# A change to a kernel

A Trainium2 kernel in raw Bass. Each change is traced through the code before it is run; then its result is given, and at the end why.

## The inputs

From the reference program:

~~~python
D_MODEL = 1024
BATCH = 1
SEQ = 256
DEPTH = 2
BRANCH_WIDTH = 512
N_BRANCHES = 3
SWA_Q_HEADS = 8
SWA_KV_HEADS = 2
SWA_GROUP = SWA_Q_HEADS // SWA_KV_HEADS
SWA_HEAD_DIM = BRANCH_WIDTH // SWA_Q_HEADS
WINDOW = 128
N_BUCKETS = 32
MAX_DISTANCE = 128
CONV_CHANNELS = BRANCH_WIDTH
CONV_WIDTH = 31
MLA_HEADS = 8
MLA_Q_RANK = 256
MLA_KV_RANK = 128
MLA_NOPE_DIM = 64
MLA_ROPE_DIM = 32
MLA_V_DIM = BRANCH_WIDTH // MLA_HEADS
ROPE_THETA = 10000.0
Q_BLOCK = 128
D_FF = 4 * D_MODEL
EPS = 1e-6
NEG_INF = -1e30
IN_SPLIT_SIZES = (
    SWA_Q_HEADS * SWA_HEAD_DIM,
    SWA_KV_HEADS * SWA_HEAD_DIM,
    SWA_KV_HEADS * SWA_HEAD_DIM,
    2 * CONV_CHANNELS,
    MLA_Q_RANK,
    MLA_KV_RANK,
    MLA_ROPE_DIM,
    N_BRANCHES * D_MODEL,
)
IN_COLS = sum(IN_SPLIT_SIZES)
IN_SPLIT_POINTS = tuple(sum(IN_SPLIT_SIZES[: i + 1]) for i in range(len(IN_SPLIT_SIZES) - 1))
DEPTH_2 = 1
GRID_W = 64
CTX_LEN = 256
H_RET = 4
RET_DK = 128
RET_DV = 128
RET_W = H_RET * RET_DV
def setup_inputs(seed=0):
    out = dict(first_inputs(seed))
    for name, value in second_inputs(seed + 1).items():
        if name != "x":
            out[name + "_2"] = value
    return out
def setup_inputs(seed=0):
    import zlib
    import numpy as np
    out = dict(_drawn_inputs(seed))
    spreads = {}
    factors = {'swa_sinks': 5.902,
     'g_q_norm': 4.025,
     'g_kv_norm': 3.303,
     'b_conv_ln': 3.579,
     'norm_mix_post_2': 4.203,
     'norm_ffn_post_2': 6.246,
     'gdn_a_log_2': 2.812,
     'ret_gn_w_2': 4.008,
     'gdn_norm_w_2': 4.677}
    for name, (base, spread) in spreads.items():
        noise = np.random.default_rng([zlib.crc32(name.encode()), seed]).standard_normal(out[name].shape)
        drawn = base * np.exp(spread * noise) if base else spread * noise
        out[name] = jnp.asarray(drawn.astype(out[name].dtype))
    for name, factor in factors.items():
        out[name] = (out[name] * factor).astype(out[name].dtype)
    return out
~~~

## The kernel

This version passes the check below. Parts that the changes do not touch are left out, as marked.

~~~python
from contextlib import ExitStack
import numpy as np
import concourse.bass as bass
import concourse.mybir as mybir
ALU = mybir.AluOpType
ACT = mybir.ActivationFunctionType
AX = mybir.AxisListType
F32 = mybir.dt.float32
I32 = mybir.dt.int32
F32R = mybir.dt.float32r
P = 128
D = 1024
T = 256
# ... lines 14 to 27 left out
RH = 4
C = 128
# ... lines 30 to 140 left out
def build(nc, stream, experts, params_once, params_layer, consts, positions, ctx_t, x_t, small, wt_rows, out):
    with ExitStack() as ctx:
# ... lines 143 to 303 left out
        MOD_FIRST = 4
# ... lines 305 to 326 left out
        def copy_bias_tile(act, i):
            act.wait_ge(s_bf, i + 1)
            nc.scalar.copy(bias_tile(i), ps[:, 2 + i, :]).then_inc(s_bc, 1)
# ... lines 330 to 348 left out
        vr = carve(6916, 4, RH, C)
        qr = carve(8964, 2, RH, C)
        qrT = carve(9988, RH, T)
# ... lines 352 to 361 left out
        ctxT = bias[:, :, :].rearrange("p h k -> p (h k)")[:, 0:KT * T].rearrange("p (k t) -> p k t", k=KT)
        sq_x = carve(23552, KT, T)
        sq2 = carve(12036, KT, 2 * T)
        bflat = bias[:, :, :].rearrange("p h k -> p (h k)")
        kr = bflat[:, 0:2048].rearrange("p (t h d) -> p t h d", t=4, h=RH)
        o_ret = bflat[:, 2048:3072].rearrange("p (t h d) -> p t h d", t=2, h=RH)
        o_gdn = qr
        stat2 = carve(11012, 2 * T)
        buf = [[carve(12036 + 3072 * d + 512 * n, RH, C) for n in range(6)] for d in range(2)]
        AT, MT, X, XT, U, PT = range(6)
# ... lines 372 to 377 left out
        r_qs = [carve(14596, RH, T), carve(15620, RH, T)]
        r_dm = carve(16644, RH, C)
        r_tmp = hT[:, 0:4, 0:C]
# ... lines 381 to 387 left out
        EARLY = [("rg", n) for n in range(4)] + [("gz", n) for n in range(4)] + [("ga", n) for n in range(4)]
        def early_home(n):
            nm, k = EARLY[n]
# ... lines 391 to 443 left out
        def C2(name, n=C, start=0):
            o = CP[name] - CP_FIRST + start
            return c2[:, o:o + n]
        la = sm[:, 0:32].rearrange("p (t c) -> p t c", t=4)
# ... lines 448 to 465 left out
        ksc = sm[:, 336:340]
        tmp_b = sm[:, 340:372].rearrange("p (t c) -> p t c", t=4)
        STEPS = [(q, s) for q in range(2) for s in range(2)]
# ... lines 469 to 475 stand in the diff
        F2 += ["gcol", "rkv100", "rkv101", "oret2", "oret3"]
        for q, s in STEPS:
            for d in range(2):
                F2 += [f"Gr{q}{s}{d}"]
            for d in range(2):
                F2 += [f"KK{q}{s}{d}", f"Br{q}{s}{d}"]
# ... lines 482 to 492 stand in the diff
                    F2 += ([f"XU{n}_{q}{s}{d}"] if n < 3 else []) + [f"UX{n}_{q}{s}{d}"]
            F2 += [f"w{q}{s}{d}" for d in range(2)] + [f"v{q}{s}{d}" for d in range(2)]
            if q:
                F2 += [f"Gq{q}{s}{d}" for d in range(2)] + [f"o{q}{s}{d}" for d in range(2)]
            F2 += [f"S{q}{s}{d}" for d in range(2)] + [f"early{3 * i + 2}"]
        F2 += [f"ga{i}" for i in range(2, 6)] + ["ryT0", "ryT1", "gyT0", "gyT1", "ga6", "ga7"]
        F2 += [f"wr{i}" for i in range(4)] + [f"wg{i}" for i in range(4)] + [f"wo{i}" for i in range(4)] + ["mnorm", "fnorm"]
        F2_AT = {name: n for n, name in enumerate(F2)}
        assert len(F2_AT) == len(F2)
        full2 = [sem(f"result_full_{b}") for b in range(8)]
        free2 = [sem(f"result_free_{b}") for b in range(8)]
        events = {name: sem(name) for name in (
            "squares", "modulated", "unit_squares", "heads_ready",
            "decay_ready", "ret_keys_scaled", "ret_scores", "ret_scores_decayed",
            "spread", "level_mask", "inverse", "u_copied", "rhs", "w_copied", "spread_q", "vnew", "queries", "tail", "heads_normed", "branch_inputs", "merged2",
# ... lines 508 to 511 left out
            "mean_squares", "roots", "x_steps", "normed", "copied", "pads_clear", "conv_inputs",
            "convs", "decay_exps",
            "ret_exps", "exponents",
# ... lines 515 to 545 left out
        def E_(name):
            return events[name]
        def b2(name):
            return F2_AT[name] % 8
        def bank2(name, *dims):
            v = ps[:, b2(name), :]
            return v if not dims else v.rearrange("p (a b) -> p a b", a=dims[0])
# ... lines 553 to 555 left out
        def got(eng, name):
            eng.wait_ge(full2[b2(name)], F2_AT[name] // 8 + 1)
        def read(eng, name):
            eng.sem_inc(free2[b2(name)], 1)
        def over(a, shape):
            return a.broadcast_to(shape)
        def heads_col(a, n=C):
            return a.rearrange("p (h o) -> p h o", o=1).broadcast_to([P, a.shape[1], n])
        def heads_row(a, h=RH):
            return a.rearrange("p (o n) -> p o n", o=1).broadcast_to([P, h, a.shape[1]])
        def second_tensor(pe):
# ... lines 567 to 589 left out
            def x_squares(src, first):
                def part(k):
                    pe.wait_ge(E_("squares"), first + k // 2)
                    return src[:, k, :]
                return part
            stats("fin", x_squares(sq_x, 1), KT, T)
            def mod_chunk(i):
                w = take().rearrange("p (f k n) -> p k f n", f=4, k=KT)
                room(pe, f"m{i}")
                for k in range(KT):
                    j = k % 4
                    mm = mul(bank2(f"m{i}", 4)[32 * j:32 * j + 32], csil_w[:, k, :], w[:, k], k < 4, k >= 4)
                done(mm, f"m{i}")
                spent()
# ... lines 604 to 609 left out
                        mm = nc.tensor.matmul(bank2(name)[:, o:o + 2], mod_row(i)[:, f * P:(f + 1) * P], lane[:, 0:2], start=True, stop=True)
                    mm.then_inc(E_("mod_turned"), 1)
                done(nc.tensor.matmul(bank2(name)[:, 64:66], mod_row(first + 3)[:, 0:P], lane[:, 0:2], start=True, stop=True), name)
            pe.wait_ge(E_("squares"), 5)
# ... lines 614 to 630 stand in the diff
                w = take()
                for h in range(4):
                    room(pe, f"{nm}{h}")
                    for k in range(KT):
                        mm = mul(bank2(f"{nm}{h}"), w[:, (h * KT + k) * P:(h * KT + k + 1) * P], hT[:, k, :], k == 0, k == KT - 1)
                    done(mm, f"{nm}{h}")
# ... lines 637 to 655 left out
            def keys_values(n):
# ... lines 657 to 660 left out
                for h in range(4):
                    mm = nc.tensor.matmul(bank2(name)[:, h * P:(h + 1) * P], r_ks[n % 2][:, h, :], vr[:, tile_of(q, s, d), h, :], start=True, stop=True)
                done(mm, name)
            xh = lambda k: hT[:, k, T:2 * T]
            token_tiles("rk", take(), range(4))
            spent()
            mod_chunk(4)
# ... lines 668 to 670 left out
            mod_chunk(5)
            features(["gqA", "gqB"], take(), xh, KT)
            spent()
            mod_chunk(6)
            conv_features("gv")
            mod_chunk(7)
# ... lines 677 to 688 left out
            mod_chunk(8)
# ... lines 690 to 692 left out
            for t in (2, 3):
                turned(f"qrT{t}", lambda h: qr[:, t - 2, h, :])
            mod_chunk(9)
# ... lines 696 to 698 left out
            mod_chunk(10)
            pe.wait_ge(E_("copied"), 4)
# ... lines 701 to 704 left out
            mod_chunk(11)
# ... lines 706 to 712 left out
            for t in range(4):
                for d, tri in enumerate(("tri_f", "tri_b")):
                    mm = nc.tensor.matmul(bank2("gcol")[:, 8 * t + 4 * d:8 * t + 4 * d + 4], C2(tri), la[:, t, 4 * d:4 * d + 4], start=True, stop=True)
            done(mm, "gcol")
# ... lines 717 to 733 stand in the diff
            def heads4(name, lhs, rhs, more=None):
                room(pe, name)
                for h in range(4):
                    y = bank2(name)[:, h * P:(h + 1) * P]
                    mm = nc.tensor.matmul(y, lhs(h), rhs(h), start=True, stop=more is None)
                    if more is not None:
                        mm = nc.tensor.matmul(y, more[0](h), more[1](h), start=False, stop=True)
                done(mm, name)
            early_chunk = [None]
            def early(n):
                if n % 4 == 0:
                    early_chunk[0] = take()
                name = f"early{n}"
                room(pe, name)
                for k in range(KT):
                    a = ((n % 4) * KT + k) * P
                    mm = mul(bank2(name)[:, 0:T], early_chunk[0][:, a:a + P], xh(k), k == 0, k == KT - 1)
                done(mm, name)
                if n % 4 == 3:
                    spent()
            for i, (q, s) in enumerate(STEPS):
# ... lines 755 to 772 stand in the diff
                        pe.wait_ge(E_("level_mask"), 2 * (4 * i + n) + d + 1)
                        if n:
# ... lines 775 to 781 stand in the diff
                        pe.wait_ge(E_("u_copied"), 2 * (3 * i + n - 1) + d + 1)
                        heads4(f"W0{n}_{q}{s}{d}", lambda h: B[U][:, h, :], lambda h: B[XT][:, h, :])
                    for d in range(2):
                        pe.wait_ge(E_("inverse"), inverse_at(i, n, 0, d))
                        heads4(f"W1{n}_{q}{s}{d}", lambda h: buf[d][U][:, h, :], lambda h: walk[d][:, h, :])
                    for d in range(2):
                        B = buf[d]
                        pe.wait_ge(E_("inverse"), inverse_at(i, n, 1, d))
                        if n < 3:
                            heads4(f"XU{n}_{q}{s}{d}", lambda h: walk[d][:, h, :], lambda h: B[U][:, h, :])
                        heads4(f"UX{n}_{q}{s}{d}", lambda h: B[U][:, h, :], lambda h: walk[d][:, h, :])
                for d in range(2):
                    B = buf[d]
                    pe.wait_ge(E_("rhs"), 2 * i + d + 1)
                    heads4(f"w{q}{s}{d}", lambda h: B[X][:, h, :], lambda h: B[XT][:, h, :])
                for d in range(2):
                    B = buf[d]
                    pe.wait_ge(E_("w_copied"), 2 * i + d + 1)
                    heads4(f"v{q}{s}{d}", lambda h: B[XT][:, h, :], lambda h: B[AT][:, h, :],
                           (lambda h: B[U][:, h, :], lambda h: state[d][:, h, :]))
                if q:
                    for d in range(2):
                        B = buf[d]
                        pe.wait_ge(E_("spread_q"), 2 * s + d + 1)
                        heads4(f"Gq{q}{s}{d}", lambda h: B[XT][:, h, :], lambda h: C2("tri_f" if d == 0 else "tri_b"))
                    for d in range(2):
                        B = buf[d]
                        pe.wait_ge(E_("vnew"), 2 * i + d + 1)
                        pe.wait_ge(E_("queries"), 2 * s + d + 1)
                        heads4(f"o{q}{s}{d}", lambda h: B[PT][:, h, :], lambda h: B[MT][:, h, :],
                               (lambda h: B[AT][:, h, :], lambda h: state[d][:, h, :]))
                for d in range(2):
                    B = buf[d]
                    pe.wait_ge(E_("vnew"), 2 * i + d + 1)
                    pe.wait_ge(E_("tail"), 2 * i + d + 1)
                    heads4(f"S{q}{s}{d}", lambda h: B[X][:, h, :], lambda h: B[MT][:, h, :])
                early(3 * i + 2)
# ... lines 819 to 821 left out
            for nm, src in (("ryT", o_ret), ("gyT", o_gdn)):
                pe.wait_ge(E_("heads_normed"), 1 if nm == "ryT" else 2)
                for t in range(2):
                    turned(f"{nm}{t}", lambda h: src[:, t, h, :])
# ... lines 826 to 836 left out
            def squares_part(first):
                def part(k):
                    pe.wait_ge(E_("squares"), first + k // 2)
# ... lines 840 to 846 left out
            for b in range(8):
                pe.wait_ge(free2[b], (len(F2) - b + 7) // 8)
            experts_tensor(pe)
        def experts_tensor(pe):
# ... lines 851 to 854 left out
                return gu[n % IN_RING][:, :].rearrange("p (m k c) -> p k m c", m=4, k=KT)[:, k]
            def weights_out(n, k, half):
                return dn[n % OUT_RING][:, :].rearrange("p (m k c) -> p k m c", m=8, k=2)[:, k, 4 * half:4 * half + 4]
            def wide(b, rows=slice(0, P)):
# ... lines 859 to 865 stand in the diff
            for t in range(2):
                for n in range(2):
                    for j in range(4):
                        z = nc.tensor.transpose(ps[:, ACC + 2 * t + n, j * P:(j + 1) * P], h2T[:, 4 * n + j, t * P:(t + 1) * P], T_("ident", P))
# ... lines 870 to 882 left out
            mm(ps[:, 3, 128:192], C2("strict_f"), sel[0], start=True, stop=True)
            mm(ps[:, 3, 192:256], ones_m, sel[0], start=True, stop=False)
            mm(ps[:, 3, 192:256], C2("strict_f"), sel[1], start=False, stop=True).then_inc(E_("tables_full"), 1)
            shared_in(1)
            pe.wait_ge(E_("routing"), 2)
            mm(ps[0:64, 2, 0:2], C2("strict_f")[0:64, 0:64], spare_n[0:64, :], start=True, stop=True).then_inc(E_("tables_full"), 1)
# ... lines 889 to 1000 left out
        def mod_row(i):
            if i < MOD_FIRST:
                return carve(24364 + 512 * i, 512)
            return (bflat[:, 2048:2560], bflat[:, 2560:3072], rope_cs[:, :, :].rearrange("p a t -> p (a t)"), T_("causal", 512))[i % 4]
        def second_scalar(act):
            link = Step(act, E_("scalar_step_2"))
            A = nc.scalar.activation
            for i in range(4):
                act.wait_ge(s_end, 4 * (LAYERS - 1) + i + 1)
                A(sq_x[:, 2 * i:2 * i + 2, :], xT[:, 2 * i:2 * i + 2, :], ACT.Square).then_inc(E_("squares"), 1)
# ... lines 1011 to 1014 left out
            def copy_mod(i):
                got(act, f"m{i}")
                if i >= 2 * MOD_FIRST:
                    act.wait_ge(E_("mod_turned"), i - MOD_FIRST + 1)
# ... lines 1019 to 1041 stand in the diff
                A(kdec[:, c:c + 1], C2("col", 1, 1 if c < 4 else 0), ACT.Exp, scale=lg)
                z = A(cdec[:, c:c + 1], lg, ACT.Exp, scale=float(C))
            z.then_inc(E_("ret_exps"), 1)
            for t in range(4):
                got(act, f"rk{t}")
                link(A(kr[:, t, :, :].rearrange("p h d -> p (h d)"), bank2(f"rk{t}"), ACT.Copy, scale=float(C ** -0.5)))
                read(act, f"rk{t}")
            act.sem_inc(E_("copied"), 1)
            copy_mod(4)
            for t in (2, 3):
                got(act, f"rq{t}")
                link(nc.scalar.copy(qr[:, t - 2, :, :].rearrange("p h d -> p (h d)"), bank2(f"rq{t}")))
                read(act, f"rq{t}")
            act.sem_inc(E_("copied"), 1)
            act.wait_ge(E_("pads_clear"), 1)
            def conv_input(name, dst, dims):
                got(act, name)
                nc.scalar.copy(dst, bank2(name, dims)).then_inc(E_("conv_inputs"), 1)
            def conv_read(name, n):
                act.wait_ge(E_("conv_inputs"), n)
                read(act, name)
# ... lines 1063 to 1065 left out
            copy_mod(5)
            for i, nm in enumerate(("gqA", "gqB")):
                conv_input(nm, gqpre[:, 2 * i:2 * i + 2, 1:T + 1], 2)
                conv_read(nm, 5 + i)
            copy_mod(6)
            for h in range(4):
                act.wait_ge(E_("convs"), h + 1)
                link(A(gkT[:, h, :], gkT[:, h, :], ACT.Silu))
                A(gkt[:, h, :, :].rearrange("p h d -> p (h d)"), gkT[:, h, :], ACT.Square).then_inc(E_("unit_squares"), 1)
# ... lines 1075 to 1077 left out
            for i in range(2):
                act.wait_ge(E_("convs"), 2 * i + 6)
                link(A(gqT[:, 2 * i:2 * i + 2, :], gqT[:, 2 * i:2 * i + 2, :], ACT.Silu))
                A(gvt[:, i, :, :].rearrange("p (a h) d -> p a (h d)", a=2), gqT[:, 2 * i:2 * i + 2, :], ACT.Square).then_inc(E_("unit_squares"), 1)
            copy_mod(7)
            got(act, "gab")
            link(nc.scalar.copy(ab, ps[:, b2("gab"), 0:64].rearrange("p (t c) -> p t c", t=4)))
            read(act, "gab")
            act.sem_inc(E_("copied"), 1)
# ... lines 1087 to 1104 left out
            act.sem_inc(E_("copied"), 1)
# ... lines 1106 to 1110 left out
            act.sem_inc(E_("decay_exps"), 1)
            copy_mod(8)
            for t in (2, 3):
                got(act, f"krT{t}")
                link(nc.scalar.copy(krT[:, :, (t - 2) * P:(t - 1) * P], bank2(f"krT{t}", 4)))
                read(act, f"krT{t}")
            for t in (2, 3):
                got(act, f"qrT{t}")
                link(nc.scalar.copy(qrT[:, :, (t - 2) * P:(t - 1) * P], bank2(f"qrT{t}", 4)))
                read(act, f"qrT{t}")
            act.sem_inc(E_("copied"), 1)
            copy_mod(9)
            for t in range(4):
                got(act, f"gkt{t}")
                link(nc.scalar.copy(gkt[:, t, :, :], bank2(f"gkt{t}", 4)))
                read(act, f"gkt{t}")
            copy_mod(10)
            act.wait_ge(E_("exponents"), 1)
            for c in range(8):
                lg = V_("ret_decay", c)
                for t in range(2):
                    z = A(r_qs[c // 4][:, c % 4, t * P:(t + 1) * P], rowb[c // 4], ACT.Exp, scale=lg)
            z.then_inc(E_("ret_exps"), 1)
            def copy_turned_values(t):
                got(act, f"gvt{t}")
                link(nc.scalar.copy(gvt[:, t, :, :], bank2(f"gvt{t}", 4)))
                read(act, f"gvt{t}")
            copy_turned_values(0)
            copy_turned_values(1)
            copy_mod(11)
            act.wait_ge(E_("exponents"), 2)
            for d in range(2):
                for h in range(4):
                    z = A((r_dm if d == 0 else r_tmp)[:, h, :], distm[d], ACT.Exp, scale=V_("ret_decay", 4 * d + h))
            z.then_inc(E_("ret_exps"), 1)
            copy_turned_values(2)
            copy_turned_values(3)
            act.sem_inc(E_("copied"), 1)
            act.wait_ge(E_("decay_ready"), 3)
            link(A(egcol, gcol, ACT.Exp))
            act.sem_inc(E_("decay_exps"), 1)
            def copy_early(n):
# ... lines 1153 to 1158 stand in the diff
                    B = buf[d]
                    act.wait_ge(E_("last"), 2 * i + d + 1)
                    A(eglast[d], glast[d], ACT.Exp)
                    link(A(etail[d], etail[d], ACT.Exp))
# ... lines 1163 to 1167 left out
                for n in range(1, 4):
                    for d in range(2):
                        got(act, f"U{n}_{q}{s}{d}")
                        link(nc.scalar.copy(buf[d][U], bank2(f"U{n}_{q}{s}{d}", 4)))
                        read(act, f"U{n}_{q}{s}{d}")
                        act.sem_inc(E_("u_copied"), 1)
                for d in range(2):
                    got(act, f"w{q}{s}{d}")
                    link(A(buf[d][U], bank2(f"w{q}{s}{d}", 4), ACT.Copy, scale=-1.0))
                    read(act, f"w{q}{s}{d}")
                    act.sem_inc(E_("w_copied"), 1)
                for d in range(2):
                    got(act, f"v{q}{s}{d}")
                    link(nc.scalar.copy(buf[d][MT], bank2(f"v{q}{s}{d}", 4)))
                    read(act, f"v{q}{s}{d}")
                    act.sem_inc(E_("vnew"), 1)
                if q:
                    for d in range(2):
                        got(act, f"Gq{q}{s}{d}")
                        link(A(buf[d][AT], bank2(f"Gq{q}{s}{d}", 4), ACT.Exp))
                        read(act, f"Gq{q}{s}{d}")
# ... lines 1189 to 1191 left out
            for i in range(2, 4):
                got(act, f"ga{i}")
                link(A(gates2(2 * i, 2), bank2(f"ga{i}", 2), ACT.Tanh, scale=0.5))
                read(act, f"ga{i}")
# ... lines 1196 to 1201 left out
            for i in range(4, 8):
                got(act, f"ga{i}")
                link(A(gates2(2 * i, 2), bank2(f"ga{i}", 2), ACT.Tanh, scale=0.5))
                read(act, f"ga{i}")
            act.sem_inc(E_("gates_ready_2"), 1)
            for i in range(4):
                got(act, f"wo{i}")
                A(sq_post[:, 2 * i:2 * i + 2, :], bank2(f"wo{i}", 2), ACT.Square, scale=0.5).then_inc(E_("squares"), 1)
            act.wait_ge(E_("mean_squares"), 12)
            A(stat3[:, 0:T], stat3[:, 0:T], ACT.Sqrt).then_inc(E_("roots"), 1)
            for i in range(4):
                act.wait_ge(E_("x_steps"), i + 5)
                A(sq_post[:, 2 * i:2 * i + 2, :], xT[:, 2 * i:2 * i + 2, :], ACT.Square).then_inc(E_("squares"), 1)
            act.wait_ge(E_("mean_squares"), 13)
            A(stat3[:, T:2 * T], stat3[:, T:2 * T], ACT.Sqrt).then_inc(E_("roots"), 1)
            for i in range(4):
# ... lines 1218 to 1220 left out
                z.then_inc(E_("modulated"), 1)
            experts_scalar(act, link)
        def experts_scalar(act, link):
# ... lines 1224 to 1226 left out
            for i in range(4):
                act.wait_ge(E_("turned"), i + 1)
                nc.scalar.copy(h2_hi[i // 2][:, 512 * (i % 2):512 * (i % 2) + 512], ps[:, 4 + i, :]).then_inc(E_("h2_rounded"), 1)
# ... lines 1230 to 1234 left out
            def copy_hidden(dst, bank, n):
                act.wait_ge(E_("hidden_turned"), n)
                nc.scalar.copy(dst, ps[:, bank, 0:256].rearrange("p (k s) -> p k s", k=2)).then_inc(E_("hidden_copied"), 1)
            for t in range(2):
                copy_hidden(hidT[:, t, :, :], t, t + 1)
            def copy_gathered(g, i):
                act.wait_ge(E_("gathered"), 4 * g + i + 1)
                nc.scalar.copy(xg[g % 2][:, 2 * i:2 * i + 2, :], ps[:, 1, :].rearrange("p (k s) -> p k s", k=2)).then_inc(E_("gathered_copied"), 1)
            for i in range(4):
                copy_gathered(0, i)
            for i in range(UNITS):
# ... lines 1246 to 1254 left out
                for half in range(2):
# ... lines 1256 to 1258 left out
                    nc.scalar.copy(y_hi[:, 512 * half:512 * half + 512], ps[:, 2 + half, :]).then_inc(E_("y_by_scalar"), 1)
# ... lines 1260 to 1264 left out
            z.then_inc(E_("squares"), 1)
# ... lines 1266 to 1306 left out
        def second_vector(dve):
            link = Step(dve, E_("vector_step_2"))
            tt, ts, stt = nc.vector.tensor_tensor, nc.vector.tensor_scalar, nc.vector.scalar_tensor_tensor
            cp, red = nc.vector.tensor_copy, nc.vector.tensor_reduce
# ... lines 1311 to 1361 left out
            dve.wait_ge(E_("copied"), 2)
# ... lines 1363 to 1381 left out
            def scale_keys(n):
# ... lines 1383 to 1386 left out
                tt(r_ks[n % 2], kr[:, tile_of(q, s, d), :, :], heads_col(kdec[:, 4 * d:4 * d + 4]), ALU.mult).then_inc(E_("ret_keys_scaled"), 1)
# ... lines 1388 to 1396 left out
            def unit_root(h):
# ... lines 1398 to 1400 left out
                read(dve, name)
# ... lines 1402 to 1404 left out
            dve.wait_ge(E_("copied"), 3)
            dt_ = vec[:, VP["dt_bias"]:VP["dt_bias"] + 8].rearrange("p (o c) -> p o c", o=1).broadcast_to([P, 4, 8])
            link(tt(la, ab[:, :, 0:8], dt_, ALU.add))
            link(ts(tmp_s, la, -1.0, None, ALU.mult))
            link(tt(tmp_s, tmp_s, la, ALU.min))
            link(ts(la, la, 0.0, None, ALU.max))
# ... lines 1411 to 1422 left out
            dve.wait_ge(E_("ret_exps"), 1)
            scale_keys(0)
            dve.wait_ge(E_("copied"), 4)
            scale_keys(1)
            add_mod("mt1", 4 * MOD_FIRST, 8 * MOD_FIRST, ())
            dve.wait_ge(E_("decay_exps"), 1)
            link(tt(la, la, tmp_s, ALU.add))
            ea = ealog.rearrange("p (o c) -> p o c", o=1).broadcast_to([P, 4, 8])
            link(ts(la, la, -1.0, None, ALU.mult))
            link(tt(la, la, ea, ALU.mult))
# ... lines 1433 to 1436 left out
            for n, (q, s, d) in enumerate(RET_STEPS):
                if n == 4:
                    add_mod("mt2", 8 * MOD_FIRST, 48, (4,))
# ... lines 1440 to 1445 stand in the diff
                    dve.sem_inc(E_("decay_ready"), 1)
                name = f"rkv{q}{s}{d}"
                got(dve, name)
                dst = r_prev[d][d if q == 0 else 1 - d]
                for h in range(4):
                    kvh = bank2(name)[:, h * P:(h + 1) * P]
                    if prev[d] is None:
                        z = cp(dst[:, h, :], kvh)
                    else:
                        z = stt(dst[:, h, :], prev[d][:, h, :], cdec[:, 4 * d + h:4 * d + h + 1], kvh, ALU.mult, ALU.add)
                link(z)
                prev[d] = dst
# ... lines 1458 to 1490 stand in the diff
                    cp(buf[d][X], heads_col(beta[:, t, e])).then_inc(E_("spread"), 1)
                    tt(be[d], beta[:, t, e], egcol[:, t, e], ALU.mult)
                for d in range(2):
                    t = tile_of(q, s, d)
                    e = slice(4 * d, 4 * d + 4)
                    g = f"{q}{s}{d}"
                    B = buf[d]
                    tri = heads_row(C2("tri_f" if d == 0 else "tri_b"))
# ... lines 1499 to 1501 left out
                    cp(glast[d], lastcol)
                    tt(etail[d], lastcol, gcol[:, t, e], ALU.subtract)
                    link(tt(B[PT], Gr, heads_col(gcol[:, t, e]), ALU.subtract))
                    read(dve, "Gr" + g)
# ... lines 1506 to 1508 left out
                for d in range(2):
                    g = f"{q}{s}{d}"
                    B = buf[d]
                    strict = heads_row(C2("strict_f" if d == 0 else "strict_b"))
                    got(dve, "KK" + g)
                    link(tt(B[AT], bank2("KK" + g, 4), strict, ALU.mult))
                    read(dve, "KK" + g)
                    got(dve, "Br" + g)
                    link(tt(B[AT], B[AT], bank2("Br" + g, 4), ALU.mult))
                    read(dve, "Br" + g)
# ... lines 1519 to 1521 left out
                    link(tt(B[MT], B[AT], heads_row(C2(lev)), ALU.mult))
                    dve.sem_inc(E_("level_mask"), 1)
                for d in range(2):
                    B = buf[d]
                    tt(B[XT], heads_row(T_("ident", P)), B[MT], ALU.subtract)
                for n in range(4):
                    for d in range(2):
                        B = buf[d]
                        g = f"{n}_{q}{s}{d}"
                        if n == 0:
                            got(dve, "U" + g)
                            link(tt(B[X], heads_row(T_("ident", P)), bank2("U" + g, 4), ALU.subtract))
                            read(dve, "U" + g)
# ... lines 1535 to 1552 left out
                    for w in range(2) if n else ():
                        for d in range(2):
                            name = f"W{w}{n}_{q}{s}{d}"
                            got(dve, name)
                            link(tt(walk[d], buf[d][XT], bank2(name, 4), ALU.subtract))
                            read(dve, name)
                            dve.sem_inc(E_("inverse"), 1)
                    for d in range(2) if n else ():
                        B = buf[d]
                        g = f"{n}_{q}{s}{d}"
                        if n < 3:
                            got(dve, "XU" + g)
                            link(tt(B[X], B[X], bank2("XU" + g, 4), ALU.subtract))
                            read(dve, "XU" + g)
                        got(dve, "UX" + g)
                        link(tt(B[XT], B[XT], bank2("UX" + g, 4), ALU.subtract))
                        read(dve, "UX" + g)
                        dve.sem_inc(E_("inverse" if n < 3 else "rhs"), 1)
                for d in range(2):
                    t = tile_of(q, s, d)
                    got(dve, f"w{q}{s}{d}")
                    link(tt(buf[d][X], gkt[:, t, :, :], heads_col(etail[d]), ALU.mult))
                    dve.sem_inc(E_("tail"), 1)
                if q:
                    for d in range(2):
                        t = tile_of(q, s, d)
                        got(dve, f"v{q}{s}{d}")
                        link(cp(buf[d][XT], heads_col(la[:, t, 4 * d:4 * d + 4])))
                        dve.sem_inc(E_("spread_q"), 1)
                    for d in range(2):
                        t = tile_of(q, s, d)
                        dve.wait_ge(E_("gq_exp"), 2 * s + d + 1)
                        link(tt(buf[d][AT], buf[d][AT], gqT[:, :, (t - 2) * P:(t - 1) * P], ALU.mult))
                        dve.sem_inc(E_("queries"), 1)
                    for d in range(2):
                        t = tile_of(q, s, d)
                        got(dve, f"o{q}{s}{d}")
                        o = o_gdn[:, t - 2, :, :]
                        if s == 0:
                            link(cp(o, bank2(f"o{q}{s}{d}", 4)))
                        else:
                            link(tt(o, o, bank2(f"o{q}{s}{d}", 4), ALU.add))
                        read(dve, f"o{q}{s}{d}")
                for d in range(2):
                    name = f"S{q}{s}{d}"
                    got(dve, name)
                    for h in range(4):
# ... lines 1600 to 1605 stand in the diff
                col = lambda a: a.rearrange("p (g o) -> p g o", o=1).broadcast_to([P, 8, C])
                if n == 0:
                    link(red(r8b, o3, AX.X, ALU.add))
                    link(ts(r8b, r8b, 1.0 / C, None, ALU.mult))
# ... lines 1610 to 1618 left out
            for nm, dst, g, z_ in (("ryT", ryT, "ret_gn", rgT), ("gyT", gyT, "gdn_norm", gzT)):
                for t in range(2):
                    got(dve, f"{nm}{t}")
                    for k in range(4):
                        z = stt(dst[:, k, t * P:(t + 1) * P], bank2(f"{nm}{t}")[:, k * P:(k + 1) * P], V_(g, k), z_[:, k, t * P:(t + 1) * P], ALU.mult, ALU.mult)
                    link(z)
                    read(dve, f"{nm}{t}")
                dve.sem_inc(E_("branch_inputs"), 1)
            dve.wait_ge(E_("gates_ready_2"), 2)
            for n, nm in enumerate(("wr", "wg")):
                for i in range(4):
                    name = f"{nm}{i}"
# ... lines 1631 to 1634 left out
                    read(dve, name)
                    if n:
                        tt(m, m, g, ALU.add).then_inc(E_("merged2"), 1)
            for i in range(4):
                got(dve, f"wo{i}")
                dve.wait_ge(E_("squares"), i + 10)
# ... lines 1641 to 1643 left out
                read(dve, f"wo{i}")
            got(dve, "mnorm")
            inv(stat3[:, 0:T], bank2("mnorm")[:, 0:T], D)
            read(dve, "mnorm")
            nc.vector.reciprocal(stat3[:, 0:T], stat3[:, 0:T]).then_inc(E_("mean_squares"), 1)
            dve.wait_ge(E_("roots"), 12)
            for i in range(4):
                pair2 = slice(2 * i, 2 * i + 2)
                link(tt(mo[:, pair2, :], mo[:, pair2, :], heads_row(stat3[:, 0:T], 2), ALU.mult))
# ... lines 1653 to 1658 left out
            for i in range(4):
                pair2 = slice(2 * i, 2 * i + 2)
                tt(h2T[:, pair2, :], xT[:, pair2, :], heads_row(stat3[:, T:2 * T], 2), ALU.mult).then_inc(E_("normed"), 1)
# ... lines 1662 to 1779 left out
            spread = lambda a, n: a.rearrange("p (j o) -> p j o", o=1).broadcast_to([P, 16, n])
# ... lines 1781 to 1791 left out
            cp(token_of[0:UNITS, :], ps[0:UNITS, 2, 0:P]).then_inc(E_("routing"), 1)
# ... lines 1793 to 1810 left out
            dve.wait_ge(E_("squares"), 18)
# ... lines 1812 to 2081 left out
        def gate_conv(act, l):
            act.wait_ge(s_cv, at(l, 1, 1))
            act.wait_ge(s_cl, at(l, 2, 1))
            nc.scalar.activation(upad[:, :, 0:T], conv[:, :, :], ACT.Square).then_inc(s_cc, 1)
# ... lines 2086 to 2093 left out
        def _(act):
            link = Step(act, a_chain)
            for l in range(LAYERS):
# ... lines 2097 to 2099 left out
                for i in range(4):
# ... lines 2101 to 2105 left out
                    nc.scalar.activation(sq_in[:, 2 * i:2 * i + 2, :], xT[:, 2 * i:2 * i + 2, :], ACT.Square).then_inc(s_sq, 1)
# ... lines 2107 to 2113 left out
                nc.scalar.copy(kv[:, :, :], pair("kv")).then_inc(free[bank_of("kv")], 1)
# ... lines 2115 to 2118 left out
                nc.scalar.activation(csq[:, 0:2, :], pair("cq"), ACT.Square).then_inc(s_cq, 1)
                nc.scalar.copy(cqT[:, :, :], pair("cq")).then_inc(free[bank_of("cq")], 1)
                wait_full(act, "ckv", l)
                nc.scalar.activation(csq[:, 2, :], pair("ckv")[:, 0, :], ACT.Square).then_inc(s_cq, 1)
# ... lines 2123 to 2174 left out
                def copy_turned(n):
# ... lines 2176 to 2178 left out
                    nc.scalar.copy(pT[:, n % 2, :], ps[:, T_BANK + n % 2, 0:384]).then_inc(s_pt, 1)
                def copy_y(m):
                    act.wait_ge(s_pv, at(l, 16, 2 * m + 2))
                    y = m if m < 4 else 4 + m
                    nc.scalar.copy(yT[:, y, :], ps[:, Y_BANK + m % 2, 0:T]).then_inc(s_y, 1)
# ... lines 2184 to 2197 left out
                def round_half(n):
# ... lines 2199 to 2202 left out
                    nc.scalar.copy(w_hi[:, n % 3, :], slot_raw[c % SLOTS][:, (n % 2) * 2048:(n % 2) * 2048 + 2048]).then_inc(s_wh, 1)
# ... lines 2204 to 2211 left out
                nc.scalar.activation(sq_mlp[:, :, :], xT[:, :, :], ACT.Square).then_inc(s_sq, 1)
                if l == LAYERS - 1:
                    act.dma_start(ctxT, ctx_t).then_inc(E_("loads2"), 16)
                for i in range(16):
# ... lines 2216 to 2220 left out
                    nc.scalar.activation(ff_hi[:, 2 * i:2 * i + 2, :], relu[:, i % 2, :].rearrange("p (h t) -> p h t", h=2), ACT.Square).then_inc(s_hh, 1)
# ... lines 2222 to 2569 left out
    got = r.results[0]["out_0"]
    return np.ascontiguousarray(got.transpose(2, 1, 0).reshape(1, T, D))
~~~

## The check

Each version is built for the chip and then run in the instruction-level simulator with its race detector on. The run must end, and the outputs must be finite and agree with the reference within bounds. A version can fail by a data race, a semaphore race, a deadlock, NaN or inf, wrong values, a read of memory that it has not written, or a refusal by the build. The simulator fills memory that was never written with NaN and refuses most reads of bytes that still belong to an earlier tile.

## Change 1, to the kernel above

~~~diff
--- before.py
+++ after.py
@@ -469,7 +469,7 @@
         def tile_of(q, s, d):
             return 2 * q + (s if d == 0 else 1 - s)
         RET_STEPS = [(q, s, d) for q, s in STEPS[:3] for d in range(2)]
-        F2 = ["fin", "cnorm", "m0", "xnorm"] + [f"m{i}" for i in range(1, MOD_FIRST)] + ["mt0"] + [f"rk{t}" for t in range(4)]
+        F2 = ["fin", "cnorm", "m0", "m1", "xnorm"] + [f"m{i}" for i in range(2, MOD_FIRST)] + ["mt0"] + [f"rk{t}" for t in range(4)]
         F2 += ["m4", "rq2", "rq3"] + [f"gk{h}" for h in range(4)] + ["m5", "gqA", "gqB", "m6"] + [f"gv{h}" for h in range(4)] + ["m7", "gab"]
         F2 += [f"l2k{h}" for h in range(4)] + ["rv0", "rv1", "l2qA", "l2qB", "rv2", "rv3", "mt1", "m8", "krT2", "krT3", "qrT2", "qrT3", "m9"]
         F2 += [f"gkt{t}" for t in range(4)] + ["m10", "rkv000", "rkv001", "gvt0", "gvt1", "m11", "rkv010", "rkv011", "gvt2", "gvt3", "mt2"]
@@ -482,11 +482,11 @@
             if q:
                 F2 += [f"KQ{q}{s}{d}" for d in range(2)]
             i = STEPS.index((q, s))
-            F2 += [f"early{3 * i}"]
+            F2 += [f"early{3 * i}"] if i else ["early0", "early1"]
             for n in range(4):
                 F2 += [f"U{n}_{q}{s}{d}" for d in range(2)]
                 if n == 0:
-                    F2 += [f"early{3 * i + 1}"]
+                    F2 += [f"early{3 * i + 1}"] if i else []
                     continue
                 F2 += [f"W{w}{n}_{q}{s}{d}" for w in range(2) for d in range(2)]
                 for d in range(2):
@@ -614,17 +614,19 @@
             stats("cnorm", lambda k: sq2[:, k, T:2 * T], KT, T)
             pe.wait_ge(s_csil, 1)
             mod_chunk(0)
+            mod_chunk(1)
             stats("xnorm", x_squares(sq2[:, :, 0:T], 6), KT, T)
-            for i in range(1, MOD_FIRST):
+            for i in range(2, MOD_FIRST):
                 mod_chunk(i)
             turn_mod("mt0", 0)
-            pe.wait_ge(E_("modulated"), 1)
             def token_tiles(nm, w, tiles):
                 for t in tiles:
                     room(pe, f"{nm}{t}")
                     if nm == "rk" and t == 2:
                         pe.wait_ge(E_("normed"), 2)
                     for k in range(KT):
+                        if nm == "rk" and t == 0 and k % 2 == 0:
+                            pe.wait_ge(E_("modulated"), k // 2 + 1)
                         mm = mul(bank2(f"{nm}{t}"), hT[:, k, t * P:(t + 1) * P], w[:, k * 512:(k + 1) * 512], k == 0, k == KT - 1)
                     done(mm, f"{nm}{t}")
             def conv_features(nm):
@@ -717,17 +719,20 @@
             keys_values(4)
             keys_values(5)
             for t in (2, 3):
-                pe.wait_ge(E_("ret_scores_decayed"), t - 1)
                 name = f"oret{t}"
                 o = (t - 2) * P
                 room(pe, name)
                 for h in range(4):
                     mm = nc.tensor.matmul(bank2(name)[:, h * P:(h + 1) * P], krT[:, h, o:o + P], qrT[:, h, o:o + P], start=True, stop=True)
                 mm.then_inc(E_("ret_scores"), 1)
-                pe.wait_ge(E_("ret_scores_decayed"), t)
+            def ret_out(t):
+                name = f"oret{t}"
+                o = (t - 2) * P
+                decayed = (r_tmp, r_dm)[t - 2]
+                pe.wait_ge(E_("ret_scores_decayed"), t - 1)
                 for h in range(4):
                     y = bank2(name)[:, h * P:(h + 1) * P]
-                    nc.tensor.matmul(y, r_tmp[:, h, :], vr[:, t, h, :], start=True, stop=False)
+                    nc.tensor.matmul(y, decayed[:, h, :], vr[:, t, h, :], start=True, stop=False)
                     nc.tensor.matmul(y, r_qs[0][:, h, o:o + P], r_prev[0][t - 2][:, h, :], start=False, stop=False)
                     mm = nc.tensor.matmul(y, r_qs[1][:, h, o:o + P], r_prev[1][t - 2][:, h, :], start=False, stop=True)
                 done(mm, name)
@@ -755,18 +760,26 @@
                 def keys(d):
                     t = tile_of(q, s, d)
                     return lambda h: gkT[:, h, t * P:(t + 1) * P]
+                if i == 0:
+                    for d in range(2):
+                        heads4(f"KK{q}{s}{d}", keys(d), keys(d))
+                    ret_out(2)
                 for d in range(2):
                     pe.wait_ge(E_("spread"), 4 * i + d + 1)
                     heads4(f"Gr{q}{s}{d}", lambda h: buf[d][U][:, h, :], lambda h: C2("tri_f" if d == 0 else "tri_b"))
+                if i == 0:
+                    ret_out(3)
+                    early(0)
                 for d in range(2):
-                    heads4(f"KK{q}{s}{d}", keys(d), keys(d))
+                    if i:
+                        heads4(f"KK{q}{s}{d}", keys(d), keys(d))
                     pe.wait_ge(E_("spread"), 4 * i + d + 3)
                     heads4(f"Br{q}{s}{d}", lambda h: buf[d][X][:, h, :], lambda h: T_("ident", P))
                 if q:
                     for d in range(2):
                         t = tile_of(q, s, d)
                         heads4(f"KQ{q}{s}{d}", keys(d), lambda h: gqT[:, h, (t - 2) * P:(t - 1) * P])
-                early(3 * i)
+                early(3 * i if i else 1)
                 for n in range(4):
                     for d in range(2):
                         B = buf[d]
@@ -775,7 +788,8 @@
                             pe.wait_ge(E_("inverse"), inverse_at(i, n - 1, 2, d))
                         heads4(f"U{n}_{q}{s}{d}", lambda h: B[MT][:, h, :], lambda h: B[X][:, h, :] if n else T_("ident", P))
                     if n == 0:
-                        early(3 * i + 1)
+                        if i:
+                            early(3 * i + 1)
                         continue
                     for d in range(2):
                         B = buf[d]
@@ -859,7 +873,7 @@
                 return ps[rows, b, :].rearrange("p (m c) -> p m c", m=4)
             for t in range(2):
                 for k in range(KT):
-                    pe.wait_ge(E_("modulated"), 2 + k // 2)
+                    pe.wait_ge(E_("modulated"), 5 + k // 2)
                     z = mm(ps[:, 2, 64 * t:64 * t + 64], h2T[:, k, t * P:(t + 1) * P],
                            w_small[:, 128 + 64 * k:192 + 64 * k], start=(k == 0), stop=(k == KT - 1))
             z.then_inc(E_("tables_full"), 1)
@@ -1019,23 +1033,23 @@
                 nc.scalar.copy(mod_row(i), bank2(f"m{i}")).then_inc(E_("mod_rows"), 1)
                 act.wait_ge(E_("mod_rows"), i + 1)
                 read(act, f"m{i}")
+            A(sq2[:, :, T:2 * T], ctxT, ACT.Square).then_inc(E_("squares"), 1)
             act.wait_ge(E_("mean_squares"), 1)
             A(stat2[:, 0:T], stat2[:, 0:T], ACT.Sqrt).then_inc(E_("roots"), 1)
-            A(sq2[:, :, T:2 * T], ctxT, ACT.Square).then_inc(E_("squares"), 1)
             for i in range(4):
                 act.wait_ge(E_("x_steps"), i + 1)
                 A(sq2[:, 2 * i:2 * i + 2, 0:T], xT[:, 2 * i:2 * i + 2, :], ACT.Square).then_inc(E_("squares"), 1)
             act.wait_ge(E_("mean_squares"), 2)
             A(stat2[:, T:2 * T], stat2[:, T:2 * T], ACT.Sqrt).then_inc(E_("roots"), 1)
-            copy_mod(0)
+            for i in range(MOD_FIRST):
+                copy_mod(i)
             act.wait_ge(E_("mean_squares"), 3)
             A(stat2[:, 0:T], stat2[:, 0:T], ACT.Sqrt).then_inc(E_("roots"), 1)
-            for i in range(1, MOD_FIRST):
-                copy_mod(i)
             act.wait_ge(E_("normed"), 1)
             for k in range(KT):
                 z = A(hT[:, k, 0:T], hT[:, k, 0:T], ACT.Identity, bias=modT[:, k, 1:2], scale=gmix[:, 0, k:k + 1])
-            z.then_inc(E_("modulated"), 1)
+                if k % 2:
+                    z.then_inc(E_("modulated"), 1)
             act.wait_ge(E_("loads2"), 48)
             for c in range(8):
                 lg = V_("ret_decay", c)
@@ -1153,6 +1167,11 @@
                 got(act, f"early{n}")
                 link(nc.scalar.copy(early_home(n), bank2(f"early{n}")[:, 0:T]))
                 read(act, f"early{n}")
+            for t in (2, 3):
+                got(act, f"oret{t}")
+                link(nc.scalar.copy(o_ret[:, t - 2, :, :], bank2(f"oret{t}", 4)))
+                read(act, f"oret{t}")
+            act.sem_inc(E_("copied"), 1)
             for i, (q, s) in enumerate(STEPS):
                 for d in range(2):
                     g = f"{q}{s}{d}"
@@ -1440,6 +1459,14 @@
                     tt(gpost, vec[:, VP["mix_post"]:VP["mix_post"] + 8], modT[:, 16:24, 0], ALU.mult)
                     tt(gffn, vec[:, VP["ffn_pre"]:VP["ffn_pre"] + 8], modT[:, 32:40, 0], ALU.mult)
                     link(tt(gpost2, vec[:, VP["ffn_post"]:VP["ffn_post"] + 8], modT[:, 40:48, 0], ALU.mult))
+                    dve.wait_ge(E_("ret_exps"), 3)
+                    tt(r_dm, r_dm, heads_row(C2("tri_f")), ALU.mult)
+                    link(tt(r_tmp, r_tmp, heads_row(C2("tri_b")), ALU.mult))
+                    link(tt(r_dm, r_dm, r_tmp, ALU.add))
+                    dve.wait_ge(E_("copied"), 5)
+                    for d in range(2):
+                        z = tt(r_qs[d], r_qs[d], qrT, ALU.mult)
+                    link(z)
                     got(dve, "gcol")
                     link(cp(gcol, ps[:, b2("gcol"), 0:32].rearrange("p (t c) -> p t c", t=4)))
                     read(dve, "gcol")
@@ -1458,33 +1485,25 @@
                 read(dve, name)
                 if n + 2 < len(RET_STEPS):
                     scale_keys(n + 2)
-            dve.wait_ge(E_("ret_exps"), 2)
-            dve.wait_ge(E_("copied"), 5)
-            for d in range(2):
-                z = tt(r_qs[d], r_qs[d], qrT, ALU.mult)
-            link(z)
-            dve.wait_ge(E_("ret_exps"), 3)
-            tt(r_dm, r_dm, heads_row(C2("tri_f")), ALU.mult)
-            link(tt(r_tmp, r_tmp, heads_row(C2("tri_b")), ALU.mult))
-            link(tt(r_dm, r_dm, r_tmp, ALU.add))
-            dve.sem_inc(E_("ret_scores_decayed"), 1)
             for t in (2, 3):
                 name = f"oret{t}"
                 dve.wait_ge(E_("ret_scores"), t - 1)
-                link(tt(r_tmp, r_dm, bank2(name, 4), ALU.mult))
+                link(tt((r_tmp, r_dm)[t - 2], r_dm, bank2(name, 4), ALU.mult))
                 dve.sem_inc(E_("ret_scores_decayed"), 1)
-                got(dve, name)
-                link(cp(o_ret[:, t - 2, :, :], bank2(name, 4)))
-                read(dve, name)
-            dve.wait_ge(E_("decay_exps"), 2)
+            dve.wait_ge(E_("copied"), 6)
+            for d in range(2):
+                cp(buf[d][U], heads_col(la[:, tile_of(0, 0, d), 4 * d:4 * d + 4])).then_inc(E_("spread"), 1)
             for d in range(2):
                 z = nc.vector.memset(state[d], 0.0)
             link(z)
+            got(dve, "oret3")
+            dve.wait_ge(E_("decay_exps"), 2)
             for i, (q, s) in enumerate(STEPS):
-                for d in range(2):
-                    t = tile_of(q, s, d)
-                    e = slice(4 * d, 4 * d + 4)
-                    cp(buf[d][U], heads_col(la[:, t, e])).then_inc(E_("spread"), 1)
+                if i:
+                    for d in range(2):
+                        t = tile_of(q, s, d)
+                        e = slice(4 * d, 4 * d + 4)
+                        cp(buf[d][U], heads_col(la[:, t, e])).then_inc(E_("spread"), 1)
                 for d in range(2):
                     t = tile_of(q, s, d)
                     e = slice(4 * d, 4 * d + 4)
@@ -1600,6 +1619,7 @@
                         z = stt(state[d][:, h, :], state[d][:, h, :], eglast[d][:, h:h + 1], bank2(name)[:, h * P:(h + 1) * P], ALU.mult, ALU.add)
                     link(z)
                     read(dve, name)
+            dve.wait_ge(E_("copied"), 7)
             for n, o in enumerate((o_ret, o_gdn)):
                 o3 = o.rearrange("p t h d -> p (t h) d")
                 q3 = oh.rearrange("p t h d -> p (t h) d")
~~~

### Trace

1. Hunks in order.
 - F2 head: `m1` moves before `xnorm`.
 - F2 steps: for step 0, `early0` and `early1` stand together before the `U0` names.
 - PE start: `mod_chunk(1)` precedes the xnorm stats. The single `modulated` wait becomes four waits inside `rk0`.
 - PE retention: both score matmuls go first with no `ret_scores_decayed` wait. `ret_out(t)` reads `r_tmp` (t=2) or `r_dm` (t=3).
 - PE step 0: KK, KK, `ret_out(2)`, Gr, Gr, `ret_out(3)`, early 0, Br, Br, early 1. `early(1)` no longer follows U0.
 - Experts PE: the wait goes from 2+k//2 to 5+k//2.
 - ACT start: the ctx square is earlier, all four `copy_mod` precede the third root, and `modulated` rises four times.
 - ACT: copies `oret2` and `oret3` to `o_ret`, then raises `copied`.
 - DVE n==4: receives the `r_dm` and `r_qs` products.
 - DVE after the loop: two decayed products, the `copied` 6 wait, the step-0 `U` spreads, the state memset, then `got oret3`.
 - DVE end: a wait for `copied` 7.

2. Head of F2 against PE. The names are fin 0, cnorm 1, m0 2, m1 3, xnorm 4, m2 5, m3 6, mt0 7, rk0 8. PE issues fin, cnorm, m0, m1, xnorm, m2, m3, mt0, in the same order, each the first use of its bank. Stats take no weight chunk, so `take()` still yields chunks 0, 1, 2, 3. The order closes.

3. Can ACT's copies of m2 and m3 before root 3 deadlock? PE reaches m2 after xnorm, whose inputs are squares 6 to 9. ACT emits those before `copy_mod(0)`. For i<8 `copy_mod` waits only for the full bank and its own `mod_rows`. PE therefore gets there without root 3, and DVE can raise `mean_squares` 3 meanwhile. No cycle follows from the printed waits.

4. Memory of the early copies: `mod_row(i)` is `carve(24364 + 512 * i, 512)`, covering 24364 to 26412, over the tail of `sq_x` (23552 to 25600). PE reads `sq_x` only in fin, and ACT has passed `mean_squares` 2 by then. Closed.

5. The ctx square loses its `mean_squares` 1 predecessor. It writes `sq2`, 12036 to 16132. ACT has waited for every `s_end` and squared x into `sq_x`, which is disjoint, as is `stat2` (11012 to 12036). The number is still squares 5, after 1 to 4. The wait for ctxT's load is not among the moved lines, so it lies in left-out code before the square.

6. `modulated`: ACT raises it after k=1, 3, 5, 7. PE at `rk0` waits 1, 2, 3, 4 at k=0, 2, 4, 6, so k=0,1 are read after count 1 and k=6,7 after count 4. The Trainium skill's PSUM page gives ScalarE a strict FIFO queue, and the old code likewise let one increment cover several ACTIVATEs. Tiles rk1 onward follow on PE. The final four increments give 5 to 8, and the experts' wait 5+k//2 is 5 to 8. No stale count remains in the printed waits.

7. Bank order in step 0. Let oret2 be position p. Then oret3 p+1, Gr p+2 and p+3, KK000 p+4, Br000 p+5, KK001 p+6, Br001 p+7, early0 p+8, early1 p+9, U0 p+10 and p+11. The first eight hold eight distinct banks, so PE may issue them out of F2 order. early0 shares oret2's bank and follows `ret_out(2)`; early1 shares oret3's and follows `ret_out(3)`. U0 reuses the Gr banks. Per-bank order of `full2` holds, and F2's length is unchanged, so the closing `free2` totals stand.

8. Can KK wait for ever? KK000's bank held mt2 (p-4), KK001's held rkv100 (p-2). DVE reads both at n=4, ahead of any wait for `ret_scores`. Br000 needs gcol, read at n=4, and Br001 needs rkv101, read at n=5. All free.

9. DVE at n==4 now waits for `ret_exps` 3 and `copied` 5 before gcol. ACT raises these without gcol: the only gcol-dependent wait, `decay_ready` 3, comes after `copied` 6. The `exponents` increment 2 is in left-out code, and it cannot lie after the loop, whose old following lines are printed without it. No cycle is visible.

10. Do PE's first scores read `krT` and `qrT` before they exist, now that the old wait is gone? The order gives krT2, krT3, qrT2, qrT3, m9, gkt0 to gkt3, m10, rkv000, rkv001. rkv001 is eight after qrT3, so its room needs ACT's `read(act, "qrT3")`, which comes after the linked copy, itself after the three before it. PE did rkv001 long before. Closed.

11. Decayed scores. DVE writes `r_tmp` = `r_dm` × oret2 and raises 1; then `r_dm` in place × oret3 and raises 2. PE waits t-1: 1 then 2. PE reads `r_tmp` in the first and `r_dm` in the second, so the in-place write meets no PE reader. DVE reads oret3's bank while PE writes oret2's, a different bank. Within one bank the heads are sequential groups, so each `start=True` clears bits only of finished heads.

12. Is the chain of waits acyclic? `ret_out(2)` needs decayed 1. Gr needs spread 1 and 2, issued before `got(dve, "oret3")`. `ret_out(3)` needs decayed 2. early 0 needs ACT's read of oret2, which follows egcol and oret2 full. Br needs spread 3 and 4, after oret3 full and `decay_exps` 2. early 1 needs ACT's read of oret3. ACT then enters its loop. Every arrow points backward.

13. Overlaps of the early spreads. `buf[0][U]` is 14084 to 14596, `buf[1][U]` 17156 to 17668. `r_qs` is 14596 to 16644 and `r_dm` 16644 to 17156, so U touches neither. `buf[1][X]`, 16132 to 16644, lies in `r_qs[1]`, but its spread stays behind `got oret3`. That full count comes after both `ret_out` calls. The addresses of `r_prev`, `r_ks` and `state` are left out. `r_ks` is finished once rkv101 is full; `r_prev` and `state` against the early writes cannot be settled from the printed lines.

14. `o_ret` by ACT: [P,4,128] from PSUM to SBUF is legal for ScalarE. Its bytes, bflat 2048 to 3072, held mod rows read by mt2, which precedes `ret_out` on PE. The `copied` counts are rk 1, rq 2, gab 3, next 4, qrT 5, gvt 6, oret 7. DVE waits for 7 before `red` on `o_ret`. Only ACT reads the banks free, once each. DVE's extra `got` is a threshold that early1 cannot pass wrongly.

15. Weighing: the counts, bank order and wait chains all close. The riskiest new access is the spread into `buf[d][U]`, with the state memset, while `ret_out` still runs. For the visible `r_qs` and `r_dm` it closes by the address ranges, and for X by `got(dve, "oret3")`. The left-out places leave a modest chance of a race. The forecast is a pass.

Verdict before the run: it passes the check (chance of passing: 83 in 100).

### Result

The version deadlocked.

~~~text
DeadlockException: Deadlock detected!
simulate(): machine quiescent with 41 timeline(s) still parked — deadlock:
  Core 0: PE waits for ACT, ACT waits for PE.
  Core 0: PE is stuck at I-8585 (Matmult, kernel.py:743): result_free_6 (Sem172) is 7 and mus
~~~

## Trying a fix

The cut message parks PE in `heads4` with `result_free_6` at 7. In `F2`, `gvt1` is name 54, `rkv100` 62 and `KK001` 70, so `KK001` needs 8, and the missing increment is DVE's `read` of `rkv100`. `KK000` got through, so `mt2` has been read: DVE stands between `mt2` and that read, where the change put `dve.wait_ge(E_("ret_exps"), 3)`. ACT raises 3 only after `exponents` 2, whose raiser is left out; likely it needs progress that DVE or PE makes later, which step 9 ruled out too early. The printed half of the cycle is PE behind DVE behind ACT. A repair has to let DVE read `gcol`, `rkv100` and `rkv101` before it waits for ACT. Placing the products after the loop supplies all three; a place inside it supplies fewer.

~~~diff
--- before.py
+++ after.py
@@ -1460,12 +1460,4 @@
                     tt(gffn, vec[:, VP["ffn_pre"]:VP["ffn_pre"] + 8], modT[:, 32:40, 0], ALU.mult)
                     link(tt(gpost2, vec[:, VP["ffn_post"]:VP["ffn_post"] + 8], modT[:, 40:48, 0], ALU.mult))
-                    dve.wait_ge(E_("ret_exps"), 3)
-                    tt(r_dm, r_dm, heads_row(C2("tri_f")), ALU.mult)
-                    link(tt(r_tmp, r_tmp, heads_row(C2("tri_b")), ALU.mult))
-                    link(tt(r_dm, r_dm, r_tmp, ALU.add))
-                    dve.wait_ge(E_("copied"), 5)
-                    for d in range(2):
-                        z = tt(r_qs[d], r_qs[d], qrT, ALU.mult)
-                    link(z)
                     got(dve, "gcol")
                     link(cp(gcol, ps[:, b2("gcol"), 0:32].rearrange("p (t c) -> p t c", t=4)))
@@ -1486,4 +1478,12 @@
                 if n + 2 < len(RET_STEPS):
                     scale_keys(n + 2)
+            dve.wait_ge(E_("ret_exps"), 3)
+            tt(r_dm, r_dm, heads_row(C2("tri_f")), ALU.mult)
+            link(tt(r_tmp, r_tmp, heads_row(C2("tri_b")), ALU.mult))
+            link(tt(r_dm, r_dm, r_tmp, ALU.add))
+            dve.wait_ge(E_("copied"), 5)
+            for d in range(2):
+                z = tt(r_qs[d], r_qs[d], qrT, ALU.mult)
+            link(z)
             for t in (2, 3):
                 name = f"oret{t}"
~~~

DVE then reads `gcol`, `rkv100` and `rkv101` without waiting for ACT's third `ret_exps`, so `KK001` gets its eighth free count and PE reaches `ret_out(2)`. The products still precede both decayed counts, and no total changes. Two risks remain: the message names ACT waiting for PE, which the printed chain does not explain, and the early spreads and state memset touch left-out addresses. Together they keep the chance moderate. Chance of passing: 50 in 100.

The patched version passed the check.

The run confirms that the hang is gone; the patched version was not run on a chip. The patch cures the fault, but by another route than its guess at the left-out raiser of `exponents` 2. It gives up the products' place at n == 4, which an inner name other than `d` would keep. "DVE stands between `mt2` and that read" is false, and so is "PE behind DVE behind ACT": no printed cycle holds DVE at the moved waits. Step 9 did not rule out a late raiser of `exponents` 2 too early either: every line of the retention loop is printed, and none raises it. "No total changes" is false as well, since the patch gives bank 6 its missing increment and takes the extra one from bank 7. "A repair has to let DVE read" before waiting is false too, and so is "a place inside it supplies fewer": with another inner name, the place at n == 4 supplies all three reads.

## Why change 1 failed

The line `for d in range(2):` added under `if n == 4:` rebinds the `d` of `for n, (q, s, d) in enumerate(RET_STEPS)`. At n = 4 the tuple is (1, 0, 0), but the inner loop leaves `d` at 1. The following `name = f"rkv{q}{s}{d}"` is then `rkv101`. DVE takes and releases `rkv101` at n = 4 and again at n = 5, and never executes `read(dve, "rkv100")`, so no order of waits can supply that count.

PE stops ahead of `ret_out(2)`, and ACT, likely at `got(act, "oret2")`, waits for PE. Moving the block behind the loop takes the rebinding out of the trip.

The same increment is missing on a chip, so the wait would hang there too: the Trainium skill's page on debugging hangs lists unsatisfiable semaphore waits as a cause. The deciding rule is Python scoping in the code. Without the hang, `r_prev` would be wrong as well, since direction 0 misses its update (not run).

The trace in hindsight. Step 8 went wrong. It found correctly that `KK001` reuses the bank of `rkv100`, but closed with "DVE reads both at n=4" without evaluating `name` at n = 4. Step 9 examined the code added at n == 4 for waits only and missed the rebinding of `d`; the try looked at waits only as well.

The printed code shows `enumerate(RET_STEPS)`, the inner `for d in range(2)`, and then `name`, `dst` and `prev[d]` using `d` in the same trip. In the version before the change, the same inner loop stood after the outer one, where the rebinding was harmless, and the patched version puts it back there.

Step 7's claim that the closing `free2` totals stand is false too: bank 6 gets one increment too few and bank 7 one too many. Step 15's claim that the counts close falls with it. Step 12 left out PE's wait for bank 6 at `KK001`, ahead of `ret_out(2)`. Step 5 also misstates the extent of `stat2`: `carve(11012, 2 * T)` ends at 11524, not 12036, which does not change its conclusion. The `spread` that step 15 called the riskiest access is not what failed, and it stands in the patched version, which passed.

To carry over. When a block containing `for d in range(2)` is moved into an unrolled loop that itself binds `d`, evaluate every later use of `d` in that trip, above all names that select a bank or semaphore to release.
